# A change to a kernel

A Trainium2 kernel in raw Bass. Each change is traced through the code before it is run; then its result is given, and at the end why.

## The inputs

From the reference program:

~~~python
D_MODEL = 1024
BATCH = 1
SEQ = 256
DEPTH = 1
HEAD_DIM = 128
HEADS_PER_GROUP = 4
ATTN_GROUPS = ((128, 1), (512, 4), (2048, 16))
N_ATTN_GROUPS = len(ATTN_GROUPS)
ATTN_HEADS = HEADS_PER_GROUP * N_ATTN_GROUPS
ATTN_QK_WIDTH = ATTN_HEADS * HEAD_DIM
ATTN_OUT_WIDTH = HEADS_PER_GROUP * HEAD_DIM
BLOCK = 128
ROPE_THETA = 500000.0
ROPE_DIM = HEAD_DIM // 4
SSM_WIDTH = 512
SSM_GROUP = 16
SSM_GROUPS = SSM_WIDTH // SSM_GROUP
SSM_STATE = 64
DT_MIN = 0.001
DT_MAX = 0.1
D_FF = -(-8 * D_MODEL // (3 * 256)) * 256
PLE_DIM = 256
EPS = 1e-6
IN_WIDTH = 3 * ATTN_QK_WIDTH + SSM_WIDTH + 2 * D_MODEL
DEPTH_2 = 2
GRID_W = 64
CTX_LEN = 256
N_MIXERS = 4
Q_BLOCK = 128
ROPE_THETA_2 = 10000.0
NORM_EPS = 1e-6
CONV_WIDTH = 31
CONV_PAD = CONV_WIDTH // 2
GQA_HEADS = 16
GQA_KV_HEADS = 4
GQA_GROUP = GQA_HEADS // GQA_KV_HEADS
GQA_HEAD_DIM = D_MODEL // GQA_HEADS
POOL_WINDOWS = (2, 4, 8, 16)
POOL_GROUP = D_MODEL // len(POOL_WINDOWS)
MLA_HEADS = 16
MLA_NOPE = 64
MLA_V = 64
def setup_inputs(seed=0):
    out = dict(first_inputs(seed))
    for name, value in second_inputs(seed + 1).items():
        if name != "x":
            out[name + "_2"] = value
    return out
def setup_inputs(seed=0):
    import zlib
    import numpy as np
    out = dict(_drawn_inputs(seed))
    spreads = {}
    factors = {'g_mix': 3.822,
     'a_re': 8.0,
     'a_im': 3.353,
     'log_dt': 3.443,
     'b_re': 4.783,
     'b_im': 4.719,
     'c_re': 4.659,
     'c_im': 4.687,
     'ctx_2': 4.027,
     'norm1_g_2': 5.177,
     'conv_b_dw_2': 8.0,
     'conv_ln_g_2': 5.015,
     'conv_ln_b_2': 8.0,
     'gqa_q_norm_2': 8.0,
     'gqa_k_norm_2': 8.0}
    for name, (base, spread) in spreads.items():
        noise = np.random.default_rng([zlib.crc32(name.encode()), seed]).standard_normal(out[name].shape)
        drawn = base * np.exp(spread * noise) if base else spread * noise
        out[name] = __import__('jax').numpy.asarray(drawn.astype(out[name].dtype))
    for name, factor in factors.items():
        out[name] = (out[name] * factor).astype(out[name].dtype)
    return out
~~~

## The kernel

This version passes the check below. Parts that the changes do not touch are left out, as marked.

~~~python
from contextlib import ExitStack
import numpy as np
import concourse.bass as bass
from concourse import mybir
ALU = mybir.AluOpType
ACT = mybir.ActivationFunctionType
F32 = mybir.dt.float32
F32R = mybir.dt.float32r
I32 = mybir.dt.int32
AX_X = mybir.AxisListType.X
P = 128
TR = 8
D = 1024
KD = D // P
T1 = 256
# ... lines 16 to 22 left out
NCHUNK = 64
# ... lines 24 to 39 left out
PHASES = [("in", 28), ("glu", 4), ("attnproj", 2), ("out", 4), ("ffn", 22), ("down", 11), ("ple", 5),
          ("pw1", 8), ("pw2", 4), ("ff1a", 16), ("ff2a", 16), ("qkv", 6), ("wo", 4), ("ff1b", 16), ("ff2b", 16)]
# ... lines 42 to 55 left out
        self.least = l
def each_block(eng, phase, body, roll=True, first=0):
    b0, n = FIRST[phase], COUNT[phase]
    l = first
    while l < n:
        if roll and l >= 4 and (b0 + l) % 4 == 0 and n - l >= 8:
            quads = (n - l - 1) // 4
            with eng.Fori(0, quads) as i:
                for k in range(4):
                    body(Pos(b0 + l + k, l + k, i))
            l += 4 * quads
        else:
            body(Pos(b0 + l, l))
            l += 1
# ... lines 70 to 76 left out
MOD_ROW = [(0, 0), (0, 1), (0, 2), (0, 3), (0, 4), (0, 5), (1, 0), (1, 1), (1, 2), (1, 4), (1, 3), (1, 5)]
MOD_BANK = [2, 2, 6, 6, 6, 4, 0, 0, 0, 3, 2, 5]
TURN_BANK = [3, 3, 7, 7, 7, 5, 1, 1, 1, 7, 7, 6]
MOD_SUM = {0: 14336, 1: 18432, 6: 12288, 7: 14336, 8: 18432, 9: 18432}
MOD_COLLECT = [0, 1, 6, 7, 8, 9]
CONSTS = [("ident", 128), ("ones", 128), ("halves", 128), ("rotg", 128), ("invf", 1),
          ("gmix", 8), ("gffn", 8), ("gfinal", 8), ("convb", 8), ("lng", 8), ("lnb", 8), ("g1", 16), ("g2", 16),
          ("bmod", 96), ("qn", 1), ("kn", 1), ("dskip", 16), ("lr", 16), ("li", 16), ("ldt", 16), ("cc", 16)]
CW = sum(w for _, w in CONSTS)
def program(nc, I, out):
    ctx = ExitStack()
    with ctx:
        def sb(name, shape, dt=F32):
            return ctx.enter_context(nc.sbuf_tensor(name, shape, dt))
        def sem(name):
            return ctx.enter_context(nc.semaphore(name))
# ... lines 93 to 100 stand in the diff
        at = 0
        for name, w in CONSTS:
            C[name] = cst[:, at:at + w]
            at += w
        rope = sb("rope", [P, 2, T1])
        rstd = sb("rstd", [P, 512])
        sp = sb("sp", [P, 24, 16])
        mods = sb("mods", [P, 2, MODS, 2])
        amul = sb("amul", [P, 8, 2])
        scc = sb("scc", [P, 46])
        stat = sb("stat", [P, 64])
        A = sb("A", [P, 22016])
        def area(start, n):
            return A[:, start:start + n]
# ... lines 115 to 145 left out
        hid1 = area(0, DFF // P * T1)
# ... lines 147 to 150 left out
        hid = area(0, 32 * 512)
        rl = area(16384, 1024).rearrange("p (r w) -> p r w", r=2)
# ... lines 153 to 159 left out
        mr1 = sb("modraw1", [P, 3, 1024])
        mw1 = sb("modrow1", [P, 2, 256])
# ... lines 162 to 167 left out
        decay = sb("decay", [P, 256])
# ... lines 169 to 180 left out
        pb = [ctx.enter_context(nc.psum_tensor(f"bank{n}", [P, 512], F32)) for n in range(8)]
        landed = [sem(f"raw_landed{n}") for n in range(RAW)]
        whi_ready = sem("whi_ready")
        wlo_ready = sem("wlo_ready")
        block_done = sem("block_done")
        bank_done = sem("bank_done")
# ... lines 187 to 216 left out
        evac = {name: sem("evac_" + name) for name, _ in PHASES}
# ... lines 218 to 264 left out
        hlo_ready = sem("hidden_lo_ready")
# ... lines 266 to 283 left out
        fin_rstd = sem("final_rstd")
        fin_spread = sem("final_rstd_spread")
        fin_done = sem("final_norm_done")
        ctx_spread = sem("ctx_rstd_spread")
        lrstd_ready = sem("ln_rstd_ready")
        lspread_done = sem("ln_rstd_spread")
        cen_ready = sem("centred_ready")
        vsq_ready = sem("var_sq_ready")
        vsum_done = sem("var_sum_done")
        lstd_ready = sem("ln_std_ready")
        lnx_ready = sem("ln_scaled_ready")
        lns_ready = sem("ln_silu_ready")
        lny_ready = sem("ln_silu_product_ready")
        lnhi_ready = sem("ln_hi_ready")
# ... lines 298 to 303 stand in the diff
        gq_rs = sem("gq_reciprocals")
        gq_sp = sem("gq_spread")
        gq_n = sem("gq_normed")
        gq_cos = sem("gq_cosine_part")
        gq_rot = sem("gq_rotated")
        gq_ready = sem("gq_ready")
        block = ctx.enter_context(nc.Block())
        def cols(w, lo, n, kn=KD):
            return w.rearrange("(c p) m -> p c m", p=P)[:, 0:kn, bass.ds(lo, n)]
        def rows(w, k0):
            return w.rearrange("(c p) m -> p c m", p=P)[:, bass.ds(k0, 2), :]
        def in_col(l):
            if l < Q0:
                return 3 * QKW + 256 * l
# ... lines 318 to 320 left out
        def source(phase, p):
# ... lines 322 to 340 left out
            if phase in ("ff1a", "ff1b"):
                return cols(I["w_ff1"][int(phase == "ff1b")], 256 * l, 256)
            if phase in ("ff2a", "ff2b"):
                return rows(I["w_ff2"][int(phase == "ff2b")], 2 * l)
# ... lines 345 to 354 left out
        def _(sync):
            def load(phase, p):
                if p.least >= 4 or FIRST[phase] >= 4:
                    sync.wait_ge(wlo_ready, p.b - 3)
                src = source(phase, p)
                dst = raw[:, p.k, :].rearrange("p (c m) -> p c m", c=src.shape[1])
                sync.dma_start(dst, src).then_inc(landed[p.k], 16)
# ... lines 362 to 377 left out
            for name, _ in PHASES:
# ... lines 379 to 467 left out
                if name == "ff1b":
# ... lines 469 to 473 left out
                    each_block(sync, name, lambda p: load(name, p), first=8)
                    continue
                each_block(sync, name, lambda p: load(name, p))
            for u in range(4):
                sync.wait_ge(evac["ff2b"], 2 * (u + 1))
# ... lines 479 to 490 left out
        def ring(at, u):
            return area(at + 512 * (u % 4), 512).rearrange("p (a t) -> p a t", a=2)
        def flat(at, u):
            return area(at + 512 * (u % 4), 512)
# ... lines 495 to 503 left out
        def quad_sums(pe, out_, s, w, first, last):
            tiles = 128 // w
            for a in range(tiles):
                for q in range(4):
                    x0 = 4 * w * a + w * q
                    mm = pe.matmul(out_[32 * q:32 * q + 32, :], C["ones"][:, 0:32], s[:, x0:x0 + w],
                                   start=(first and a == 0), stop=(last and a == tiles - 1))
# ... lines 511 to 530 left out
        def hi_parts(act, r):
            for u in range(NU[r]):
                act.wait_ge(n_ready, NBASE[r] + u + 1)
                act.activation(ahi[:, 512 * u:512 * u + 512], flat(NB_AT[r], u), ACT.Copy).then_inc(nhi_ready, 1)
        def lo_part(eng, r, u):
            eng.wait_ge(nhi_ready, NBASE[r] + u + 1)
            eng.tensor_tensor(alo[:, 512 * u:512 * u + 512], flat(NB_AT[r], u),
                              ahi[:, 512 * u:512 * u + 512].bitcast(F32), ALU.subtract).then_inc(nlo_ready, 1)
        def modulated(act, r, layer, shift):
            for u in range(NU[r]):
                nb = ring(NB_AT[r], u)
                act.wait_ge(n_ready, NBASE[r] + u + 1)
                for a in range(2):
                    c, t = (u, a) if NU[r] == 8 else (2 * u + a, 0)
                    x0 = 512 * u + 256 * a
                    i = act.activation(ahi[:, x0:x0 + 256], nb[:, a, :], ACT.Identity,
                                       bias=mods[:, layer, 8 * shift + c, t:t + 1])
                i.then_inc(nhi_ready, 1)
        def wait_norm(pe, r, kc=None):
            n = NU[r] if kc is None else (kc // 2 + 1 if NU[r] == 4 else kc + 1)
            pe.wait_ge(nlo_ready, NBASE[r] + n)
# ... lines 552 to 555 left out
        def half(bank, m):
            return pb[bank][:, 256 * m:256 * m + 256]
# ... lines 558 to 565 left out
        def _(act):
            chain = [0]
            def link(ins):
                chain[0] += 1
                ins.then_inc(ach, 1)
                act.wait_ge(ach, chain[0])
            def hi(p_b, q, k):
                b, kk, qq = p_b + 2, (k + 2) % 4, q + (k + 2) // 4
                act.wait_ge(landed[kk], qq * 16 + 16)
                act.wait_ge(block_done, p_b + 1)
                act.activation(whi[:, k % 2, :], raw[:, kk, :], ACT.Copy).then_inc(whi_ready, 1)
            def ahead(p):
                if not (p.least + 2 >= COUNT[ph[0]] and ph[0] == PHASES[-1][0]):
                    hi(p.b, p.q, p.k)
            ph = ["in"]
# ... lines 581 to 585 left out
            for b in range(2):
                act.wait_ge(landed[b], 16)
                act.activation(whi[:, b, :], raw[:, b, :], ACT.Copy).then_inc(whi_ready, 1)
# ... lines 589 to 612 left out
            def attention_pt(n):
# ... lines 614 to 616 left out
                for kt in range(1 + n % 2):
                    c = act.activation(pt[:, 384 * kt:384 * kt + 384], pb[2 + kt][:, 0:384], ACT.Copy)
                c.then_inc(pt_ready, 1)
            def attention_out(n):
                c0 = 2048 + 256 * (n // 2) + 128 * (n % 2)
                act.wait_ge(o_done, n + 1)
                act.activation(ahi[:, c0:c0 + 128], pb[6][:, 0:128], ACT.Copy).then_inc(ohi_ready, 1)
# ... lines 624 to 631 left out
            def chunk_inputs(j):
                act.wait_ge(evac["in"], 2)
                u4 = ssm_u.rearrange("p (c j) k -> p c j k", c=4)
                for s in range(4):
                    act.activation(u4[32 * s:32 * s + 32, :, j, :],
                                   u_s[32 * j:32 * j + 32, :, :].rearrange("p c (k s) -> p c k s", s=4)[:, :, :, s],
                                   ACT.Copy).then_inc(u4_ready, 1)
            def wv_copies(c):
# ... lines 640 to 642 left out
                for s in range(2):
                    i = act.activation(wv[:, s, :, :], pb[2 + 2 * s][:, :].rearrange("p (j w) -> p j w", j=4), ACT.Copy)
# ... lines 645 to 653 left out
            def yhi(c):
                act.wait_ge(gelu_ready, 16 * (c // 2 + 1))
                act.activation(ahi[:, 3072 + 256 * c:3328 + 256 * c], u_s[:, c, :], ACT.Copy).then_inc(yhi_ready, 1)
            def mod_rows(n):
# ... lines 658 to 663 left out
                act.activation(mw1[:, n % 2, :], pb[MOD_BANK[n]][:, 0:256], ACT.Copy).then_inc(modrow_ready, 1)
            for l in range(28):
# ... lines 666 to 668 left out
                bank = pb[l % 2][:, :].rearrange("p (a t) -> p a t", a=2)
                act.wait_ge(block_done, p.b + 1)
                if l < Q0:
                    act.activation(u_s[:, 2 * l:2 * l + 2, :], bank, ACT.Copy).then_inc(evac["in"], 1)
                    if l == 1:
                        rotary_sines()
                elif l < K0:
                    act.activation(q_s[:, 2 * (l - Q0):2 * (l - Q0) + 2, :], bank, ACT.Copy).then_inc(evac["in"], 1)
                elif l < V0:
                    act.activation(k_s[:, 2 * (l - K0):2 * (l - K0) + 2, :], bank, ACT.Copy).then_inc(evac["in"], 1)
                elif l < GATE0:
                    act.activation(v_s[:, :, 256 * (l - V0):256 * (l - V0) + 256], bank, ACT.Copy)\
                       .then_inc(evac["in"], 1)
                else:
                    if l == GATE0:
                        act.wait_ge(y_done, NBATCH)
                    act.activation(gates[:, 2 * (l - GATE0):2 * (l - GATE0) + 2, :], bank, ACT.Tanh, scale=0.5)\
# ... lines 686 to 696 left out
            ph[0] = "glu"
            def after_glu(l):
                p = Pos(FIRST["glu"] + l, l)
                ahead(p)
                if l % 2:
                    act.wait_ge(block_done, p.b + 1)
# ... lines 703 to 711 left out
            def mix_hi(j):
                for n in (2 * j, 2 * j + 1):
                    act.wait_ge(mix_ready, n + 1)
                    act.activation(ahi[:, 512 * n:512 * n + 512], mix[:, 512 * n:512 * n + 512], ACT.Copy)\
                       .then_inc(mixhi_ready, 1)
            ph[0] = "attnproj"
# ... lines 718 to 721 left out
            ph[0] = "out"
            each_block(act, "out", but_last("out"))
# ... lines 724 to 727 left out
            ph[0] = "ffn"
            def act_ffn(p):
                ahead(p)
                if p.least % 2 == 0:
                    act.wait_ge(block_done, p.b + 1)
# ... lines 733 to 735 left out
            def hidden_hi(l, base, total, w, h, at, l_static):
# ... lines 737 to 739 left out
                if l_static + 2 >= 4:
                    act.wait_ge(block_done, base + l - 1)
                act.activation(ahi[:, at + w * s:at + w * s + w], h[:, bass.ds(w * (l + 2), w)], ACT.Copy)\
# ... lines 743 to 749 left out
            each_block(act, "ffn", act_ffn_last)
            ph[0] = "down"
# ... lines 752 to 757 left out
            each_block(act, "down", act_down, roll=False)
            act.wait_ge(p_landed, 16)
            act.activation(ahi[:, 3584:4096], pin, ACT.Copy).then_inc(phi_ready, 1)
            for u in range(4):
                act.wait_ge(evac["down"], u + 1)
                act.activation(ahi[:, 512 * u:512 * u + 512].rearrange("p (a t) -> p a t", a=2),
                               X[:, 0, 2 * u:2 * u + 2, :], ACT.Copy).then_inc(xhi_ready, 1)
            last_ahead("down")
            ph[0] = "ple"
            for l in range(5):
                p = Pos(FIRST["ple"] + l, l)
                but_last("ple")(p)
                act.wait_ge(block_done, p.b + 1)
                if l == 0:
                    for s in range(4):
                        c = act.activation(plep[:, 512 * s:512 * s + 512], pb[s][:, :], ACT.Copy)
# ... lines 774 to 792 left out
            ph[0] = "pw1"
# ... lines 794 to 798 left out
            def act_pw1(p):
# ... lines 800 to 803 left out
                if p.least % 2:
                    act.wait_ge(block_done, p.b + 1)
# ... lines 806 to 813 left out
            each_block(act, "pw1", act_pw1, roll=False)
# ... lines 815 to 822 left out
            for u in range(KD + 1):
# ... lines 824 to 826 left out
                    if u >= 4:
                        act.wait_ge(lny_ready, u - 3)
                    act.activation(csq[:, u % 4, :], cu, ACT.Sigmoid, scale=C["lng"][:, u:u + 1],
                                   bias=C["lnb"][:, u:u + 1])
                    act.activation(cu, cu, ACT.Identity, scale=C["lng"][:, u:u + 1], bias=C["lnb"][:, u:u + 1])\
                       .then_inc(lns_ready, 1)
                if u >= 1:
                    v = u - 1
                    act.wait_ge(lny_ready, v + 1)
                    act.activation(ahi[:, 512 * v:512 * v + 512], cacc[:, v, :, :].rearrange("p s t -> p (s t)"),
                                   ACT.Copy).then_inc(lnhi_ready, 1)
            mod_rows(4)
            ph[0] = "pw2"
            each_block(act, "pw2", but_last("pw2"))
# ... lines 841 to 859 stand in the diff
            modulated(act, 4, 0, 3)
            mod_rows(5)
            def up2(name, hbase, w, u_at):
                def body(p):
                    if p.least == COUNT[name] - 1:
                        for l in (-2, -1):
                            if w == 1024:
                                act.wait_ge(chunks_free, l + 3)
                            act.wait_ge(hid_sq, hbase + w // 512 * (l + 3))
                            hidden_hi(l, 0, 16, w, hid, u_at, l)
                    if name == "ff1a" and p.least in (6, 10, 14):
                        mod_rows(6 + (p.least - 6) // 4)
                    relus(p)
                    if name == "ff1b" and p.least == 0:
                        mod_rows(11)
                ph[0] = name
                each_block(act, name, body, roll=name != "ff1a")
            def down2(name, hbase, w, u_at):
                ph[0] = name
                base = FIRST[name]
                act.wait_ge(hid_sq, hbase + (32 if w == 1024 else 16))
                def body(p):
                    if p.least == 0:
                        act.wait_ge(block_done, base)
                    hidden_hi(p.l, base, 16, w, hid, u_at, p.least)
                    but_last(name)(p)
                each_block(act, name, body, roll=False)
# ... lines 887 to 903 left out
            ph[0] = "qkv"
            for l in range(6):
# ... lines 906 to 910 left out
                act.wait_ge(block_done, p.b + 1)
                if l == 0:
                    for m in range(2):
                        c = act.activation(kg[:, m, :], pb[m][:, :], ACT.Copy)
                elif l == 1:
                    for a in range(2):
                        c = act.activation(vg[:, 2 * a:2 * a + 2, :], pb[2 + a][:, :].rearrange("p (a w) -> p a w", a=2),
                                           ACT.Copy)
                else:
                    c = act.activation(qg[:, 2 * (l - 2):2 * (l - 2) + 2, :],
                                       pb[2 + l][:, :].rearrange("p (a t) -> p a t", a=2), ACT.Copy)
# ... lines 922 to 933 left out
            def gpt(i):
# ... lines 935 to 937 left out
                for s in range(1 if copied_on_dve(i) else 2):
                    act.activation(ptg[:, i % 2, 512 * s:512 * s + 512], pb[4 + s][:, :], ACT.Copy).then_inc(pt_ready, 1)
            def gout(c):
                act.wait_ge(o_done, TR + 2 * c + 2)
                act.activation(ahi[:, 256 * c:256 * c + 256], pb[6 + c % 2][:, 0:256], ACT.Copy).then_inc(ohi_ready, 1)
# ... lines 943 to 951 left out
            ph[0] = "wo"
            each_block(act, "wo", but_last("wo"))
# ... lines 954 to 957 left out
            up2("ff1b", 32, 512, 2048)
            down2("ff2b", 32, 512, 2048)
        @block.vector
        def _(dve):
            chain = [0]
            def link(ins):
                chain[0] += 1
                ins.then_inc(dch, 1)
                dve.wait_ge(dch, chain[0])
            def lo(p_b, k):
                dve.wait_ge(whi_ready, p_b + 3)
                dve.tensor_tensor(wlo[:, k % 2, :], raw[:, (k + 2) % 4, :], whi[:, k % 2, :].bitcast(F32),
                                  ALU.subtract).then_inc(wlo_ready, 1)
            ph = ["in"]
            def ahead(p):
                if not (p.least + 2 >= COUNT[ph[0]] and ph[0] == PHASES[-1][0]):
# ... lines 974 to 1014 left out
            def split_first(b):
                dve.wait_ge(whi_ready, b + 1)
                dve.tensor_tensor(wlo[:, b, :], raw[:, b, :], whi[:, b, :].bitcast(F32), ALU.subtract)\
                   .then_inc(wlo_ready, 1)
# ... lines 1019 to 1080 left out
            def output_powers(c, first, end):
                t_ = ca[c]
                for t in range(first, end):
# ... lines 1084 to 1129 left out
            def rotate(n):
# ... lines 1131 to 1133 left out
                cb = rope[0:32, 0, :].unsqueeze(1).broadcast_to([32, 2, T1])
                sbb = rope[0:32, 1, :].unsqueeze(1).broadcast_to([32, 2, T1])
# ... lines 1136 to 1163 left out
            def attention_lo(n):
                c0 = 2048 + 256 * (n // 2) + 128 * (n % 2)
                dve.wait_ge(ohi_ready, n + 1)
                dve.tensor_tensor(alo[:, c0:c0 + 128], pb[6][:, 0:128], ahi[:, c0:c0 + 128].bitcast(F32),
# ... lines 1168 to 1174 left out
            def store_mods(layer, turned, m0, n_m, bank):
# ... lines 1176 to 1178 left out
                for n in range(2):
                    i = dve.tensor_tensor(
                        mods[:, layer, 8 * m0:8 * (m0 + n_m), :].rearrange("p (a n) s -> p a n s", n=2)[:, :, n, :]
                        .rearrange("p (m g) s -> p m g s", m=n_m),
                        pb[bank][:, 256 + 16 * m0:256 + 16 * (m0 + n_m)]
# ... lines 1184 to 1200 left out
            ph[0] = "glu"
# ... lines 1202 to 1217 left out
            ph[0] = "attnproj"
            def mix_lo(j):
                dve.wait_ge(mixhi_ready, j + 1)
                dve.tensor_tensor(alo[:, 512 * j:512 * j + 512], mix[:, 512 * j:512 * j + 512],
                                  ahi[:, 512 * j:512 * j + 512].bitcast(F32), ALU.subtract).then_inc(mixlo_ready, 1)
            for l in range(2):
# ... lines 1224 to 1226 left out
                dve.wait_ge(block_done, p.b + 1)
# ... lines 1228 to 1235 left out
            ph[0] = "out"
            def wait_bank(name, u, count):
                if u < count - 1:
                    dve.wait_ge(bank_done, {"down": 0, "ff2a": 3, "ff2b": 10}[name] + u + 1)
                else:
                    dve.wait_ge(block_done, FIRST[name] + COUNT[name])
# ... lines 1242 to 1248 left out
            def add_to_x(name, p, bank):
                dve.wait_ge(block_done, p.b + 1)
                xu = X[:, 0, 2 * p.l:2 * p.l + 2, :]
                dve.tensor_tensor(xu, xu, bank[:, :].rearrange("p (a t) -> p a t", a=2), ALU.add)\
# ... lines 1253 to 1270 left out
            each_block(dve, "out", lambda p: add_to_x("out", p, pb[4 + p.l]))
            norm_gain(1, C["gffn"])
            last_ahead("out")
            ph[0] = "ffn"
            def dve_ffn(p):
# ... lines 1276 to 1282 left out
                dve.wait_ge(block_done, p.b + 1)
                dve.tensor_tensor(hid1[:, bass.ds(512 * p.h, 512)], tg1[:, r, :], pb[p.k][:, :], ALU.mult)\
# ... lines 1285 to 1287 left out
            each_block(dve, "ffn", dve_ffn, roll=False)
            ph[0] = "down"
# ... lines 1290 to 1293 left out
            each_block(dve, "down", dve_down, roll=False)
# ... lines 1295 to 1300 left out
            for u in range(4):
                dve.wait_ge(xhi_ready, u + 1)
                dve.tensor_tensor(alo[:, 512 * u:512 * u + 512].rearrange("p (a t) -> p a t", a=2),
                                  X[:, 0, 2 * u:2 * u + 2, :],
                                  ahi[:, 512 * u:512 * u + 512].bitcast(F32).rearrange("p (a t) -> p a t", a=2),
                                  ALU.subtract).then_inc(xlo_ready, 1)
            last_ahead("down")
            ph[0] = "ple"
# ... lines 1309 to 1354 left out
            def shifted_lo(r, u, layer, shift):
                nb = ring(NB_AT[r], u)
                dve.wait_ge(nhi_ready, NBASE[r] + u + 1)
                for a in range(2):
                    c, t = (u, a) if NU[r] == 8 else (2 * u + a, 0)
                    x0 = 512 * u + 256 * a
                    i = dve.scalar_tensor_tensor(alo[:, x0:x0 + 256], nb[:, a, :],
                                                 mods[:, layer, 8 * shift + c, t:t + 1],
                                                 ahi[:, x0:x0 + 256].bitcast(F32), ALU.add, ALU.subtract)
                i.then_inc(nlo_ready, 1)
            def norm_mod(r, layer, shift, g):
# ... lines 1366 to 1373 left out
                for u in range(NU[r] + 1):
                    if u < NU[r]:
# ... lines 1376 to 1378 left out
                        for a in range(2):
                            c, t = (u, a) if NU[r] == 8 else (2 * u + a, 0)
                            i = dve.scalar_tensor_tensor(nb[:, a, :], X[:, t, c, :], amul[:, c, t:t + 1],
                                                         rs[:, T1 * t:T1 * t + T1], ALU.mult, ALU.mult)
# ... lines 1383 to 1387 left out
            ph[0] = "pw1"
            added = [0]
            def taps_of(h, k0, k1):
                for k in range(k0, k1):
                    for m in range(2):
                        c = 2 * h + m
                        w = vtaps[:, VTAPS * c + k:VTAPS * c + k + 1]
                        src_ = stage[:, h % 2, m, :, VTAP0 + k:VTAP0 + k + T1]
# ... lines 1396 to 1407 left out
            def dve_pw1(p):
# ... lines 1409 to 1416 left out
                if p.least % 2:
# ... lines 1418 to 1426 left out
                    for m in range(2):
                        c = p.l - 1 + m
                        dve.wait_ge(sig_ready, 15 + c + 1)
                        dve.tensor_tensor(stage[:, h % 2, m, :, 15:15 + T1],
# ... lines 1431 to 1436 left out
            each_block(dve, "pw1", dve_pw1, roll=False)
# ... lines 1438 to 1453 left out
            for u in range(KD + 2):
# ... lines 1455 to 1462 left out
                if u >= 2:
                    v = u - 2
                    dve.wait_ge(lnhi_ready, v + 1)
                    dve.tensor_tensor(alo[:, 512 * v:512 * v + 512], cacc[:, v, :, :].rearrange("p s t -> p (s t)"),
                                      ahi[:, 512 * v:512 * v + 512].bitcast(F32), ALU.subtract).then_inc(lnlo_ready, 1)
            def gated_add(layer, gate, c, s, src):
                xs = X[:, s, c, :]
                return dve.scalar_tensor_tensor(xs, src, mods[:, layer, 8 * gate + c, s:s + 1], xs,
                                                ALU.mult, ALU.add)
            ph[0] = "pw2"
            for l in range(4):
                p = Pos(FIRST["pw2"] + l, l)
                dve.wait_ge(block_done, p.b + 1)
                if l == 2:
                    store_mods(0, 5, 4, 1, 7)
                for m in range(2):
                    for s in range(2):
                        i = gated_add(0, 2, 2 * l + m, s, pb[2 * p.k + m][:, 256 * s:256 * s + 256])
# ... lines 1481 to 1484 left out
            ph[0] = "ff1a"
# ... lines 1486 to 1495 left out
            each_block(dve, "ff1a", dve_ff1a, roll=False)
            ph[0] = "ff2a"
# ... lines 1498 to 1501 left out
            each_block(dve, "ff2a", dve_ff2a, roll=False)
            for c in range(8):
                wait_bank("ff2a", c, 8)
                for s in range(2):
                    i = gated_add(0, 5, c, s, pb[c][:, 256 * s:256 * s + 256])
# ... lines 1507 to 1509 left out
            ph[0] = "qkv"
# ... lines 1511 to 1520 left out
            def head_rotate(e):
# ... lines 1522 to 1524 left out
                sbb = gtab[:, 1, :].unsqueeze(1).broadcast_to([P, w // 256, T1])
                dve.wait_ge(gq_rot, e + 1)
                link(dve.tensor_tensor(b.rearrange("p (a t) -> p a t", t=T1),
                                       pb[UNIT_BANK[e]][:, 0:w].rearrange("p (a t) -> p a t", t=T1), sbb, ALU.mult))
# ... lines 1529 to 1562 left out
            def glo(c):
                dve.wait_ge(ohi_ready, TR + c + 1)
                dve.tensor_tensor(alo[:, 256 * c:256 * c + 256], pb[6 + c % 2][:, 0:256],
                                  ahi[:, 256 * c:256 * c + 256].bitcast(F32), ALU.subtract).then_inc(olo_ready, 1)
# ... lines 1567 to 1584 left out
                    glo((i - 5) // 2)
                if i == GSTEPS + 1:
                    ahead(Pos(FIRST["qkv"] + 4, 4))
            ahead(Pos(FIRST["qkv"] + 5, 5))
            ph[0] = "wo"
            for l in range(4):
                p = Pos(FIRST["wo"] + l, l)
                dve.wait_ge(block_done, p.b + 1)
                for m in range(2):
                    i = gated_add(1, 2, 2 * l + m, 0, pb[l][:, 256 * m:256 * m + 256])
                i.then_inc(evac["wo"], 1)
                but_last("wo")(p)
            norm_mod(6, 1, 3, C["g2"][:, 8:16])
            last_ahead("wo")
# ... lines 1599 to 1613 stand in the diff
            def link(ins):
                chain[0] += 1
                ins.then_inc(pch, 1)
                pool.wait_ge(pch, chain[0])
            pool.memset(tab[:, 0, :, 0:1], 1.0)
            pool.memset(h_s[:, :, :, 0:1], 0.0)
            for t in ca:
                for s in range(2):
                    i = pool.memset(t[:, s, :, 0:3, :], 0.0)
            i.then_inc(zero_ready, 1)
            link(pool.memset(tab[:, 1, :, 0:1], 0.0))
            for u in range(4):
                lo_part(pool, 0, u)
            pool.wait_ge(sin_out, 2)
# ... lines 1628 to 1718 left out
            for c in range(4):
                pool.wait_ge(yhi_ready, c + 1)
                pool.tensor_tensor(alo[:, 3072 + 256 * c:3328 + 256 * c], u_s[:, c, :],
                                   ahi[:, 3072 + 256 * c:3328 + 256 * c].bitcast(F32), ALU.subtract)\
# ... lines 1723 to 1727 left out
            def hidden_lo(n, first, end, w, h, at):
                for l in range(first, end):
                    s = l % 4
                    pool.wait_ge(hhi_ready, n + l + 1)
                    pool.tensor_tensor(alo[:, at + w * s:at + w * s + w], h[:, w * l:w * l + w],
                                       ahi[:, at + w * s:at + w * s + w].bitcast(F32), ALU.subtract)\
                        .then_inc(hlo_ready, 1)
            hidden_lo(0, 0, 11, 512, hid1, 2048)
            pool.wait_ge(phi_ready, 1)
            pool.tensor_tensor(alo[:, 3584:4096], pin, ahi[:, 3584:4096].bitcast(F32), ALU.subtract)\
                .then_inc(plo_ready, 1)
            pool.wait_ge(evac["ple"], 4)
            for r in range(2):
                pool.memset(stage[:, r, :, :, 0:15], 0.0)
                i = pool.memset(stage[:, r, :, :, 15 + T1:PADW], 0.0)
            i.then_inc(pad_ready, 1)
            def squares_of(n, first, end):
                with pool.Fori(first // 2, end // 2) as i:
                    for m in range(2):
                        pool.wait_ge(relu_ready, 2 * i + (n + m + 1))
                        pool.tensor_tensor(hid[:, bass.ds(1024 * i + 512 * m, 512)], rl[:, m, :], rl[:, m, :],
                                           ALU.mult).then_inc(hid_sq, 1)
            squares_of(0, 0, 30)
            hidden_lo(11, 0, 2, 1024, hid, 0)
            squares_of(0, 30, 32)
            hidden_lo(11, 2, 16, 1024, hid, 0)
            def cosine_part(e):
                n = UNITS[e]
                w = 512 if n < 4 else 256
                pool.wait_ge(gq_n, e + 1)
                if e >= 2:
                    pool.wait_ge(gq_ready, e - 1)
                pool.tensor_tensor(gt1[:, n % 2, 0:w].rearrange("p (a t) -> p a t", t=T1),
                                   area(512 * n, w).rearrange("p (a t) -> p a t", t=T1),
                                   gtab[:, 0, :].unsqueeze(1).broadcast_to([P, w // 256, T1]), ALU.mult)\
                    .then_inc(gq_cos, 1)
# ... lines 1764 to 1772 stand in the diff
            def three(out_, w_hi, w_lo, a_hi, a_lo, start, stop, **kw):
# ... lines 1774 to 1779 stand in the diff
            def feature_block(p, kn, outs, at, t, chunk_wait=None, free=False):
                pe.wait_ge(wlo_ready, p.b + 1)
                (wh, wl), w = tiles(p, kn)
                ms = range(w // P)
                for c, m in ([(c, m) for c in range(kn) for m in ms] if (chunk_wait or free) and t == 512 else
                             [(c, m) for m in ms for c in range(kn)]):
                    if chunk_wait and m == 0:
                        chunk_wait(c)
                    mm = three(outs(m), wh[:, c, P * m:P * m + P], wl[:, c, P * m:P * m + P],
                               ahi[:, at + t * c:at + t * c + t], alo[:, at + t * c:at + t * c + t],
                               c == 0, c == kn - 1)
                    if free and m == ms[-1] and c in (1, 3):
                        mm.then_inc(chunks_free, 1)
                mm.then_inc(block_done, 1)
            def token_block(p, t, na):
                pe.wait_ge(wlo_ready, p.b + 1)
                (wh, wl), _ = tiles(p, KD)
                for a in range(na):
                    for c in range(KD):
                        x0 = t * c + P * a
                        bank = pb[(p.l % 2 if na == 2 else 2 + a // 2)]
                        mm = three(bank[:, 256 * (a % 2):256 * (a % 2) + 256], ahi[:, x0:x0 + P], alo[:, x0:x0 + P],
                                   wh[:, c, :], wl[:, c, :], c == 0, c == KD - 1)
                mm.then_inc(block_done, 1)
            def row_block(p, at, t, last, bank0=0, tile_wait=None):
                pe.wait_ge(wlo_ready, p.b + 1)
                (wh, wl), _ = tiles(p, 2)
                s = at + 2 * t * (p.least % 4)
                per = 512 // t
                for c, m in ([(c, m) for m in range(8) for c in range(2)] if last else
# ... lines 1810 to 1813 left out
                    mm = three(o_, wh[:, c, P * m:P * m + P], wl[:, c, P * m:P * m + P],
                               ahi[:, s + t * c:s + t * c + t], alo[:, s + t * c:s + t * c + t],
                               p.least == 0 and c == 0 and m % per == 0, last and c == 1,
                               skip_group_check=True)
                    if last and c == 1 and m % per == per - 1 and m < 7:
                        mm.then_inc(bank_done, 1)
                mm.then_inc(block_done, 1)
# ... lines 1821 to 1830 left out
            def mod_pieces(first, n):
                for g in range(first, first + n):
                    mod_piece(g)
            def mod_collect(n):
                pe.wait_ge(modraw_used, KD * (n + 1))
                for s in range(2):
                    for q in range(4):
                        x0 = MOD_SUM[n] + D * s + 256 * q
                        mm = pe.matmul(pb[MOD_BANK[n]][32 * q:32 * q + 32, 0:256], pickrow[:, 1 - s:33 - s],
                                       area(x0, 256), start=(s == 0), stop=(s == 1))
                mm.then_inc(mod_summed, 1)
            def mod_turn(n):
                pe.wait_ge(modrow_ready, n + 1)
                pick = C["ident"].rearrange("p (g w) -> p g w", g=4)[:, :, 0:2]
                for h in range(2):
                    x0 = 256 + 16 * MOD_ROW[n][1] + 8 * h
                    mm = pe.matmul(pb[TURN_BANK[n]][:, x0:x0 + 8], mw1[:, n % 2, P * h:P * h + P], pick,
# ... lines 1848 to 1861 left out
            def ssm_bu(c):
# ... lines 1863 to 1867 left out
                for s in range(2):
                    for j in range(4):
                        x0 = 256 * s + NCHUNK * j
                        mm = pe.matmul(pb[5][:, x0:x0 + NCHUNK], wv[:, s, j, :], ssm_u[:, 4 * c + j, :],
# ... lines 1872 to 1914 left out
            def turn_probs(n):
# ... lines 1916 to 1918 left out
                for kt in range(1 + n % 2):
                    for g in range(NG):
                        x0 = 384 * kt + P * g
                        mm = pe.transpose(pb[2 + kt][:, P * g:P * g + P], pr[:, n % 2, x0:x0 + P], C["ident"])
# ... lines 1923 to 1944 left out
            for l in range(28):
# ... lines 1946 to 1948 left out
                if V0 <= l < GATE0:
                    token_block(p, T1, 2)
                else:
                    feature_block(p, KD, lambda m: half(l % 2, m), 0, T1,
# ... lines 1953 to 1965 left out
            for l in range(4):
# ... lines 1967 to 1975 left out
                feature_block(Pos(FIRST["glu"] + l, l), 4, lambda m: half(b0 + m // 2, m % 2), 3072, T1)
                attention(28 - ATT0 + l)
            pe.wait_ge(olo_ready, TR)
            for l in range(2):
                feature_block(Pos(FIRST["attnproj"] + l, l), 4, lambda m: half(4 + 2 * l + m // 2, m % 2), 2048, T1)
            for l in range(4):
                feature_block(Pos(FIRST["out"] + l, l), KD, lambda m: half(4 + l, m), 0, T1,
# ... lines 1983 to 1985 left out
            def pe_ffn(p):
                if p.least >= 4:
                    pe.wait_ge(evac["ffn"], 2 * p.h - 2)
                feature_block(p, KD, lambda m: half(p.k, m), 0, T1,
                              (lambda c: wait_norm(pe, 1, c)) if p.least == 0 else None)
            each_block(pe, "ffn", pe_ffn)
            for l in range(11):
                pe.wait_ge(hlo_ready, l + 1)
                row_block(Pos(FIRST["down"] + l, l), 2048, T1, l == 10, 4)
# ... lines 1995 to 2002 left out
            for l in range(5):
                p = Pos(FIRST["ple"] + l, l)
                if l == 0:
                    feature_block(p, 2, lambda m: half(m // 2, m % 2), 3584, T1)
                else:
                    feature_block(p, KD, lambda m: half(3 + l, m), 0, T1,
# ... lines 2009 to 2036 left out
            def convolve(c):
# ... lines 2038 to 2045 left out
                for g in range(TAP_GROUPS):
                    for q in range(4):
                        mm = pe.matmul(pb[4 + c % 2][32 * q:32 * q + 32, :], taps[:, c % 4, g, q, :],
                                       shifted[:, r, q, m, :, 4 * g:4 * g + T1], start=(g == 0),
# ... lines 2050 to 2098 left out
            def pe_ff1(p, one, r):
                if p.least >= 4:
                    pe.wait_ge(relu_ready, 32 + p.l - 3 if one else 2 * p.l - 6)
                feature_block(p, KD, (lambda m: half(p.k, m)) if one else (lambda m: pb[2 * p.k + m][:, :]), 0,
                              T1 if one else 512, (lambda c: wait_norm(pe, r, c)) if p.least == 0 else None,
                              not one and p.least == 15)
            def pe_ff1a(p):
# ... lines 2106 to 2111 left out
                pe_ff1(p, False, 4)
                n = 6 + (p.least - 5) // 4
                if p.least in (5, 9, 13):
                    pe.wait_ge(relu_ready, 2 * p.least)
# ... lines 2116 to 2118 left out
            each_block(pe, "ff1a", pe_ff1a, roll=False)
            pe.wait_ge(mod_ready, 7)
            def pe_ff2(p, name, n, at, t):
                pe.wait_ge(hlo_ready, n + 1 + p.l)
                row_block(p, at, t, p.least == COUNT[name] - 1, 0 if t == 512 else 4,
                          (lambda m: pe.wait_ge(relu_ready, 25 + m)) if t == 512 and p.least == 0 else None)
            each_block(pe, "ff2a", lambda p: pe_ff2(p, "ff2a", 11, 0, 512))
# ... lines 2126 to 2132 left out
            def head_sums(e):
                n = UNITS[e]
                pe.wait_ge(gq_sq, e + 1)
                for q in range(4):
                    x0 = 512 * n + P * q
                    mm = pe.matmul(pb[UNIT_BANK[e]][32 * q:32 * q + 32, 0:128], C["halves"][:, 48:80], gsq[:, x0:x0 + P],
# ... lines 2139 to 2155 left out
            for l in range(6):
# ... lines 2157 to 2166 left out
                else:
                    pe.wait_ge(wlo_ready, p.b + 1)
                    (wh, wl), _ = tiles(p, KD)
                    for m in range(2):
# ... lines 2171 to 2173 left out
                        for c in range(KD):
                            mm = three(half(2 + l, m), wh[:, c, P * m:P * m + P], wl[:, c, P * m:P * m + P],
                                       ahi[:, 512 * c:512 * c + 256], alo[:, 512 * c:512 * c + 256],
                                       c == 0, c == KD - 1)
                    mm.then_inc(block_done, 1)
# ... lines 2179 to 2193 left out
            def gturn(i):
# ... lines 2195 to 2197 left out
                for b in range(2):
                    for kt in range(4):
                        x0 = 256 * (kt % 2) + P * b
                        mm = pe.transpose(pb[4 + kt // 2][:, x0:x0 + P], pg[:, i % 3, b, P * kt:P * kt + P],
# ... lines 2202 to 2229 left out
                    pe.wait_ge(gq_ready, 5)
                if 0 <= i - 2 < GSTEPS:
                    gturn(i - 2)
                if i == 5:
                    pe.wait_ge(gq_ready, 6)
                if i >= 3:
                    gweigh(i - 3)
            pe.wait_ge(olo_ready, TR + 8)
            for l in range(4):
                feature_block(Pos(FIRST["wo"] + l, l), KD, lambda m: half(l, m), 0, T1)
            mod_pieces(88, 4)
            sums(pe, 6)
            spread(pe, 6)
            mod_pieces(92, 4)
# ... lines 2244 to 2253 stand in the diff
    f = np.float32
    rot = np.zeros((P, P), f)
    for m in range(P):
        rot[m + 16 if m % 32 < 16 else m - 16, m] = -1 if m % 32 < 16 else 1
    halves = np.zeros((P, P), f)
    halves[:64, :64] = halves[64:, 64:] = 1
    invf = np.zeros((P, 1), f)
    invf[:32, 0] = np.tile(f(500000.0) ** (-np.arange(16, dtype=f) * f(2.0) / f(32)), 2)
    t = np.arange(T1)
    inv = f(10000.0) ** (-np.arange(16, dtype=f) / f(16))
    row, col = (t // 64).astype(f)[:, None] * inv, (t % 64).astype(f)[:, None] * inv
    ang = np.concatenate([row, row, col, col] * 2, axis=1).T
    gtab = np.stack([np.cos(ang), np.sin(ang)], axis=1).astype(f)
    q, k = np.arange(P)[:, None], np.arange(P)[None, :]
# ... lines 2268 to 2275 left out
def kernel(**a):
# ... lines 2277 to 2295 left out
    consts = np.concatenate([parts[name] for name, _ in CONSTS], axis=1)
# ... lines 2297 to 2319 left out
    arrays = dict(
        x=tokens(a["x"][0]), ctx=tokens(a["ctx_2"][0]), p=tokens(a["p"][0, 0]).reshape(P, 512), consts=consts,
        bs=bs, ct=ct, pos=np.broadcast_to(a["positions"], (32, T1)), gtab=gtab, masks=masks,
# ... lines 2323 to 2334 left out
    out = nc.dram_tensor("out_t", (P, KD, T1), F32, kind="ExternalOutput").ap()
# ... lines 2336 to 2338 left out
    return np.ascontiguousarray(got.transpose(2, 1, 0)).reshape(1, T1, D)
~~~

## The check

Each version is built for the chip and then run in the instruction-level simulator with its race detector on. The run must end, and the outputs must be finite and agree with the reference within bounds. A version can fail by a data race, a semaphore race, a deadlock, NaN or inf, wrong values, a read of memory that it has not written, or a refusal by the build. The simulator fills memory that was never written with NaN and refuses most reads of bytes that still belong to an earlier tile.

## Change 1, to the kernel above

~~~diff
--- before.py
+++ after.py
@@ -93,8 +93,8 @@
         raw = sb("raw", [P, RAW, BLK])
         whi = sb("whi", [P, 2, BLK], F32R)
         wlo = sb("wlo", [P, 2, BLK], F32R)
-        ahi = sb("ahi", [P, 4096], F32R)
-        alo = sb("alo", [P, 4096], F32R)
+        apair = sb("apair", [P, 2, 4096], F32R)
+        ahi, alo = apair[:, 0, :], apair[:, 1, :]
         X = sb("X", [P, 2, KD, T1])
         cst = sb("cst", [P, CW])
         C = {}
@@ -298,6 +298,7 @@
         lnlo_ready = sem("ln_lo_ready")
         relu_ready = sem("relu_ready")
         hid_sq = sem("hidden_ready")
+        half_out = sem("upper_half_of_bank_out")
         gq_sq = sem("gq_squares")
         gq_ms = sem("gq_sums")
         gq_std = sem("gq_std")
@@ -841,19 +842,18 @@
             def relus(p):
                 ahead(p)
                 act.wait_ge(block_done, p.b + 1)
-                one = ph[0] == "ff1b"
-                for m in range(1 if one else 2):
-                    if one:
-                        n, w = p.l, 32 + p.l
-                        par, src = (p.least % 2), pb[p.k]
-                        first = p.least < 2
-                    else:
-                        n, w = p.l * 2 + m, p.l * 2 + m
-                        par, src = m, pb[2 * p.k + m]
-                        first = p.least < 1
-                    if not first:
-                        act.wait_ge(hid_sq, w - 1)
-                    act.activation(rl[:, par, :], src[:, :], ACT.Relu).then_inc(relu_ready, 1)
+                if ph[0] == "ff1b":
+                    if p.least >= 2:
+                        act.wait_ge(hid_sq, 32 + p.l - 1)
+                    for m in range(2):
+                        i = act.activation(rl[:, p.least % 2, T1 * m:T1 * m + T1],
+                                           pb[2 * (p.k % 2) + m][:, T1:2 * T1], ACT.Copy)
+                    i.then_inc(half_out, 1)
+                    return
+                for m in range(2):
+                    if p.least >= 1:
+                        act.wait_ge(hid_sq, p.l * 2 + m - 1)
+                    act.activation(rl[:, m, :], pb[2 * p.k + m][:, :], ACT.Relu).then_inc(relu_ready, 1)
             squares(act, 4, lambda u: [(evac["pw2"], u + 1)])
             std(act, 4)
             last_ahead("pw2")
@@ -1599,15 +1599,22 @@
             ph[0] = "ff1b"
             def dve_ff1b(p):
                 ahead(p)
+                dve.wait_ge(half_out, p.l + 1)
+                for m in range(2):
+                    half = rl[:, p.least % 2, T1 * m:T1 * m + T1]
+                    i = dve.tensor_tensor(half, pb[2 * (p.k % 2) + m][:, 0:T1], half, ALU.add)
+                link(i)
+                dve.scalar_tensor_tensor(hid[:, bass.ds(512 * p.l, 512)], rl[:, p.least % 2, :], 0.0, rl[:, p.least % 2, :],
+                                         ALU.max, ALU.mult).then_inc(hid_sq, 1)
                 if p.least == 2:
                     store_mods(1, 12, 5, 1, 6)
             each_block(dve, "ff1b", dve_ff1b)
             ph[0] = "ff2b"
             each_block(dve, "ff2b", ahead)
             for c in range(8):
-                if c % 2 == 0:
-                    wait_bank("ff2b", c // 2, 4)
-                gated_add(1, 5, c, 0, pb[4 + c // 2][:, 256 * (c % 2):256 * (c % 2) + 256]).then_inc(evac["ff2b"], 1)
+                wait_bank("ff2b", c, 8)
+                link(gated_add(1, 5, c, 0, pb[c][:, T1:2 * T1]))
+                gated_add(1, 5, c, 0, pb[c][:, 0:T1]).then_inc(evac["ff2b"], 1)
         @block.gpsimd
         def _(pool):
             chain = [0]
@@ -1764,9 +1771,7 @@
             pool.wait_ge(gtab_landed, 16)
             for e in range(6):
                 cosine_part(e)
-            squares_of(32, 0, 14)
             hidden_lo(27, 0, 2, 512, hid, 2048)
-            squares_of(32, 14, 16)
             hidden_lo(27, 2, 16, 512, hid, 2048)
         @block.tensor
         def _(pe):
@@ -1774,6 +1779,31 @@
                 pe.matmul(out_, w_hi, a_hi, start=start, stop=False, **kw)
                 pe.matmul(out_, w_hi, a_lo, start=False, stop=False, **kw)
                 return pe.matmul(out_, w_lo, a_hi, start=False, stop=stop, **kw)
+            def joined(bank, w_hi, w_lo, x0, start, stop):
+                pe.matmul(bank[:, :].rearrange("p (a t) -> p a t", a=2), w_hi, apair[:, :, x0:x0 + T1],
+                          start=start, stop=False, skip_group_check=True)
+                return pe.matmul(bank[:, 0:T1], w_lo, ahi[:, x0:x0 + T1], start=False, stop=stop, skip_group_check=True)
+            def joined_feature_block(p, chunk_wait):
+                pe.wait_ge(wlo_ready, p.b + 1)
+                (wh, wl), w = tiles(p, KD)
+                for m in range(2):
+                    for c in range(KD):
+                        if chunk_wait and m == 0:
+                            chunk_wait(c)
+                        mm = joined(pb[2 * (p.k % 2) + m], wh[:, c, P * m:P * m + P], wl[:, c, P * m:P * m + P],
+                                    T1 * c, c == 0, c == KD - 1)
+                mm.then_inc(block_done, 1)
+            def joined_row_block(p, at, last):
+                pe.wait_ge(wlo_ready, p.b + 1)
+                (wh, wl), _ = tiles(p, 2)
+                s = at + 2 * T1 * (p.least % 4)
+                for c, m in ([(c, m) for m in range(8) for c in range(2)] if last else
+                             [(c, m) for c in range(2) for m in range(8)]):
+                    mm = joined(pb[m], wh[:, c, P * m:P * m + P], wl[:, c, P * m:P * m + P], s + T1 * c,
+                                p.least == 0 and c == 0, last and c == 1)
+                    if last and c == 1 and m < 7:
+                        mm.then_inc(bank_done, 1)
+                mm.then_inc(block_done, 1)
             def tiles(p, kn):
                 w = BLK // kn
                 return (t[:, p.k % 2, :].rearrange("p (c m) -> p c m", c=kn) for t in (whi, wlo)), w
@@ -2244,10 +2274,17 @@
             def pe_ff1b(p):
                 if p.least == 1:
                     mod_turn(11)
-                pe_ff1(p, True, 6)
+                if p.least >= 2:
+                    pe.wait_ge(hid_sq, 32 + p.l - 1)
+                joined_feature_block(p, (lambda c: wait_norm(pe, 6, c)) if p.least == 0 else None)
             each_block(pe, "ff1b", pe_ff1b)
             pe.wait_ge(mod_ready, 9)
-            each_block(pe, "ff2b", lambda p: pe_ff2(p, "ff2b", 27, 2048, 256))
+            def pe_ff2b(p):
+                pe.wait_ge(hlo_ready, 28 + p.l)
+                if p.least == 0:
+                    pe.wait_ge(hid_sq, 48)
+                joined_row_block(p, 2048, p.least == 15)
+            each_block(pe, "ff2b", pe_ff2b)
 def chunked(v, n=KD):
     return np.asarray(v).reshape(n, P).T
 def constants():
~~~

### Trace

1. Hunks in order.
 - `apair` [P, 2, 4096] replaces `ahi` and `alo`, which become its two views.
 - New semaphore `half_out`.
 - ACT `relus`: the ff1b branch copies columns 256:512 of banks `2 * (p.k % 2) + m` into `rl`.
 - DVE `dve_ff1b`: adds the lower halves, calls `link(i)`, squares into `hid`, increments `hid_sq`.
 - DVE tail of ff2b: eight banks, two adds per bank with a `link`.
 - Pool: `squares_of(32, ...)` removed.
 - PE: `joined`, `joined_feature_block` and `joined_row_block` added; `pe_ff1b` and `pe_ff2b` use them.

2. `apair`: the byte total is the same, 2 * 4096 * 4. The moving operand `apair[:, :, x0:x0 + T1]` is [128, 2, 256] with a step of 4096 elements inside one partition, so 512 columns, the limit of one bank. Dim 0 still holds the partitions. ff1b reads `ahi` at 256 * c up to 2048, and ff2b's ring lies at 2048 to 4096, so the areas remain separate.

3. Arithmetic of `joined`: the first matmul puts w_hi*a_hi in columns 0:256 and w_hi*a_lo in 256:512; the second adds w_lo*a_hi to 0:256. The sum of the halves equals the three products of `three`. `start` comes with a matmul that covers the whole bank, so the Trainium skill's page on PSUM (a starting matmul clears the written-bits of the whole 2 KiB bank) gives no clash between the halves. One accumulation chain owns each bank.

4. Positions: the phase lengths before ff1b add up to 28+4+2+4+22+11+5+8+4+16+16+6+4 = 130. Block l=0 has b=130, so k=2 and banks 0 and 1; l=1 has k=3 and banks 2 and 3; l=2 returns to 0 and 1.

5. Does PE overwrite a bank still being read? At l=2 it waits `hid_sq` >= 32 + 2 - 1 = 33, which is reached once block 0's square is done. At l=15 it waits for 46, block 13's square. Each square comes after both of DVE's reads and, through `half_out`, after ACT's copies. At l=0 the banks last held `wo`; DVE's `gated_add` reads come before `norm_mod(6, ...)`, whose parts `wait_norm` awaits. The bank of that norm's spread sum is not printed, so whether it meets bank 0 or 1 stays undecided.

6. ACT and `rl`: two slots of 512, parity `p.least % 2`. At l=2 the wait is again 33, so slot 0 is free of block 0's square. At l=0 and 1 no wait stands, but the ff1a squares had finished: `down2("ff1a", ...)` waits for `hid_sq` 32 on ACT. ACT copies serially, and the increment sits on the second copy.

7. `hid_sq` now has two incrementing engines. Pool's 32 increments end before ff2a; DVE's begin after ff2a, qkv and wo, each of which depends on that value. So 33 can only mean block 0 of ff1b. `hidden_hi`'s waits of 33 and 34 at the last ff1b block, and `down2`'s 48, match 32 + 16.

8. Removed waits: Pool waited `relu_ready` > 32 only in the deleted `squares_of` calls, and PE's `pe_ff1(p, True, 6)` is gone. ff2b's `pe_ff2` used no `relu_ready` at t=256. Sync's special lines in ff1b are left out and cannot be judged.

9. DVE body, straight-line trips. `each_block` runs l=0 to 5 unrolled: at l=4, 134 % 4 = 2, so no loop begins. With `link` starting at count C, block 0 makes `dch` C+1 and waits for C+1, and so on to C+6 at l=5. The square reads `rl` after both adds land. Each add has one PSUM input and one SBUF input, which is legal, and max(x, 0) * x is the squared ReLU.

10. DVE body, rolled trips. At l=6, 136 % 4 = 0 and 16 - 6 = 10 >= 8, so `quads = (10 - 1) // 4 = 2`, and `with eng.Fori(0, quads) as i` holds four bodies, for l=6..9 and then 10..13. The call `each_block(dve, "ff1b", dve_ff1b)` leaves `roll=True`. Is `link` right inside a loop? Its lines are `chain[0] += 1`, `ins.then_inc(dch, 1)`, `dve.wait_ge(dch, chain[0])`. `chain[0]` is a Python number fixed while the code is built and holds no `i`.

11. Values: the four bodies are traced once with waits C+7, C+8, C+9, C+10. First trip: `dch` rises through C+7..C+10 and each wait holds properly. Second trip, l=10: `dch` already reads C+10 before the adds begin, and the wait is again C+7. It passes at once. The square of block 10, `dve.scalar_tensor_tensor(hid[...], rl[:, p.least % 2, :], 0.0, ...)`, is then released with no wait on the two adds that write the same `rl` slot.

12. Can engine order rescue it? The page on the VectorE states that the pipeline drain does not make a same-engine read-after-write safe; stale reads were measured without a semaphore. Between the adds and the square there is no other wait. `half_out` comes before the adds and concerns ACT. So the write of `rl[:, 0, 256:512]` and its read have no order at l=10, likewise at 11, 12 and 13.

13. Do other rolled DVE bodies use `link` safely? ffn, down, pw1, ff1a and ff2a are called with `roll=False`; "out" has four blocks and never rolls; the old ff1b body contained no printed `link`, and ff2b's body is only `ahead`. So this is a new combination.

14. After the loop the Python count is C+10 while `dch` is C+14. The links at l=14 and 15 wait for C+11 and C+12, also already passed, and the links between the two `gated_add` calls on X in the tail are stale by four as well. These are later instances of the same fault.

15. Tail and PE of ff2b: `bank_done` had 3 from down and 7 from ff2a, so base 10 with eight banks, u=0..6, gives 11..17, matching `m < 7`. PE waits `hid_sq` 48 before banks 0 to 3 are reused and `mod_ready` 9 before bank 6. The counts of `evac["ff2b"]` stay at 8, which sync's 2 * (u + 1) needs.

16. Weighing: the certain fault is the stale `link` wait in the second trip of the rolled DVE loop, which leaves the adds and the square on `rl` unordered at l=10. It is met before the stale tail links. Wrong values could follow, but the race detector should report the access pair first. A less certain rival is the unseen bank of the last norm. The forecast is a data race.

Verdict before the run: it fails with a data race (chance of passing: 5 in 100).

### Result

The version failed with a data race.

~~~text
RaceCondition: Single-core race (core 0)
READ(A) without proper synchronization with prior op WRITE(A) which is DVE instruction #1095, but this READ is only synchronized with DVE instructions through #1092.
Prior Instruction I-4218 : DVE TensorTensor wait:S[upper_half_of_bank_out]>=R[DVE_tmp_4215] out=[dt.float32@A_set+16384:[[22016, 128], [1, 256]]] in=[dt.float32@bank0_set:[[512, 128], [1, 256]], dt.float32@A_set+16384:[[22016, 128], [1, 256]]] op=AluOpType.add 
Current Instruction I-4229 : DVE TensorScalarPtr out=[dt.float32@A_set:R[DVE_tmp_4227][[22016, 128], [1, 512]]] in=[dt.float32@A_set+16384:[[22016, 128], [1, 512]], 0, dt.float32@A_set+16384:[[22016, 128], [1, 512]]] op0=AluOpType.max reverse0=False op1=AluOpType.mult reverse1=False apply_transpose=False is_tensor_scalar_addr=False is_scalar_tensor_tensor=True is_tensor_tensor_scan=False negate_second_output=False  update:S[hidden_ready]++1
~~~

## Trying a fix

Step 11 found this fault: #1095 is block 10's first add, from bank0 into `rl` slot 0 (A_set+16384), and the square reads that slot synchronized only through #1092, block 9's linked add. `roll=False` renews every count, mending step 14's stale links too.

~~~diff
--- before.py
+++ after.py
@@ -1609,5 +1609,5 @@
                 if p.least == 2:
                     store_mods(1, 12, 5, 1, 6)
-            each_block(dve, "ff1b", dve_ff1b)
+            each_block(dve, "ff1b", dve_ff1b, roll=False)
             ph[0] = "ff2b"
             each_block(dve, "ff2b", ahead)
~~~

Sixteen traced bodies give `link` sixteen successive counts, so each square waits for its own adds, and the tail's eight links start from the true total. Slots, banks and semaphore totals stay unchanged. The run had reached block 10, so the earlier blocks' orderings held. The main risk is a hidden fault in ff2b, whose eight-bank accumulation and tail have not run yet; its recounted waits of 11 to 17 and 48 agree. Chance of passing: 88 in 100.

The patched version passed the check.

The pass confirms that a target of its own for each block closes the race, and that the ff2b accumulation and tail behind it run clean in the simulator; the patched version was not run on a chip. It cures the fault and gives up only the rolled form of the DVE's ff1b loop. That #1092 is "block 9's linked add" is only likely: it counts an instruction of `ahead`, partly left out. No other printed rolled body calls `link`.

## Why change 1 failed

A wait that must hold for the work of its own trip needs a target that advances with the loop, unless the semaphore is set back between trips. The rule follows from the code: `link` takes its target from a Python count, and `each_block` traces a rolled body once for all trips. Before the change Pool's `squares_of` also ran in a `Fori`, but its wait, `2 * i + (n + m + 1)`, holds `i` and so moved with each trip.

A chip may be exposed too: the Trainium skill's page on the VectorE gives a measured stale tail when a copy reads the end of what the op just before wrote. Here that pair is the second add and the square, though the square reads that end last. The first add has one op between, which that page says removes the stale read.

The trace in hindsight. Steps 10 and 11 decided it. Step 6 is false in "`down2("ff1a", ...)`": `down2` serves the ff2 phases, and the 1024-wide call is not printed; its wait for 32 stands in `down2`. Step 7 is too strong in "end before ff2a": Pool calls `hidden_lo(11, 0, 2, 1024, hid, 0)` before `squares_of(0, 30, 32)`, so ff2a's first two blocks may start before the last two increments; later blocks of ff2a do depend on them, so 33 still means block 0 of ff1b. The C+6 in step 9 leaves out any link inside `store_mods`, whose body is partly left out; the argument does not depend on it. The stale links of step 14 are absent from the patched version, where the counts match. The pass closes step 5's doubt about banks 0 and 1, and step 8's about sync, for the simulator only.

To carry over. When a helper that waits on a build-time counter is added to a loop body, check whether the loop is rolled: from the second trip the constant target is already met, and later waits stay behind by the missed increments.
